# A change to a kernel

A Trainium2 kernel in raw Bass. Each change is traced through the code before it is run; then its result is given, and at the end why.

## The inputs

From the reference program:

~~~python
D_MODEL = 1024
BATCH = 1
SEQ = 256
DEPTH = 2
CHUNK = 64
N_MIXERS = 2
N_ATTN_LAYERS = (DEPTH + 1) // 2
N_REC_LAYERS = DEPTH // 2
N_HEADS = 16
HEAD_DIM = D_MODEL // N_HEADS
LEFT_CHUNKS = 8
BAND_CHUNKS = LEFT_CHUNKS + 1
BAND = BAND_CHUNKS * CHUNK
MAX_REL_DIST = 128
N_REL = 2 * MAX_REL_DIST + 1
NEG_INF = -1e30
D_RNN = D_MODEL
N_RG_BLOCKS = 8
RG_BLOCK = D_RNN // N_RG_BLOCKS
CONV_WIDTH = 4
RG_C = 8.0
D_FF = 4 * D_MODEL
RMS_EPS = 1e-6
DEPTH_2 = 1
N_MEM = 256
EPS = 1e-6
GLA_HEADS = 4
GLA_DK = D_MODEL // (2 * GLA_HEADS)
GLA_DV = D_MODEL // GLA_HEADS
GLA_RANK = 16
GLA_GATE_NORM = 16.0
GLA_CHUNK = 64
DSA_HEADS = 8
DSA_KV_HEADS = 2
DSA_HD = D_MODEL // DSA_HEADS
IDX_HEADS = 8
IDX_DIM = 64
TOPK_MAX = 256
Q_BLOCK = 128
REL_BUCKETS = 32
REL_MAX_DIST = 128
X_HEADS = 4
X_HD = D_MODEL // X_HEADS
N_BRANCH = 3
W_IN_COLS = 11352
_drawn_inputs = setup_inputs
def setup_inputs(seed=0):
    out = dict(first_inputs(seed))
    for name, value in second_inputs(seed + 1).items():
        if name != "x":
            out[name + "_2"] = value
    return out
def setup_inputs(seed=0):
    import zlib
    import numpy as np
    out = dict(_drawn_inputs(seed))
    spreads = {}
    factors = {'rec_b_ga': 21.372,
     'rec_b_gx': 5.686,
     'g_mem_2': 8.0,
     'b_gla_a_2': 8.0,
     'g_gla_2': 8.0,
     'rel_bias_2': 6.223}
    for name, (base, spread) in spreads.items():
        noise = np.random.default_rng([zlib.crc32(name.encode()), seed]).standard_normal(out[name].shape)
        drawn = base * np.exp(spread * noise) if base else spread * noise
        out[name] = __import__('jax').numpy.asarray(drawn.astype(out[name].dtype))
    for name, factor in factors.items():
        out[name] = (out[name] * factor).astype(out[name].dtype)
    return out
~~~

## The kernel

This version passes the check below. Parts that the changes do not touch are left out, as marked.

~~~python
from contextlib import ExitStack
from math import log
import numpy as np
import concourse.bass as bass
from concourse import mybir
P = 128
S = 256
D = 1024
NC = D // P
F32 = mybir.dt.float32
F32R = mybir.dt.float32r
ALU = mybir.AluOpType
# ... lines 13 to 19 stand in the diff
GONE = -3e38
TAKEN = -3.4e38
LOGS = "natural_log_exp_and_others"
VEC = [("norm_mix", 16), ("norm_mlp", 16), ("norm_final", 8), ("rec_b_in", 16), ("rec_conv_w", 32),
# ... lines 24 to 28 left out
NV = sum(n for _, n in VEC)
# ... lines 30 to 46 left out
    out += [("xz", i) for i in range(4)] + [("tg", 0), ("tg", 1)]
    out += [("wg", 0), ("wg", 1), ("tg", 2), ("tg", 3), ("wg", 2), ("wg", 3)]
    return out + [("tx", i) for i in range(4)] + [("wx", i) for i in range(4)] + [("wf", i) for i in range(4)]
# ... lines 50 to 58 stand in the diff
ROWS_ADDED = {"wo": 0, "w2_0": 4, "rout": 8, "w2_1": 12}
ATTN_STEPS = [s for i in range(1, 4) for s in (("wk", i, 0), ("wk", i, 1), ("wq", i, 0), ("wq", i, 1))] + \
             [("wo", i, p) for i in range(3) for p in range(2)]
# ... lines 62 to 68 stand in the diff
    def wait_ge(self, sem, n):
        if n > self.passed.get(sem, 0):
            self.passed[sem] = n
            self.eng.wait_ge(sem, n)
def build(nc, A, out):
    ctx = ExitStack()
    def sem(name):
        return ctx.enter_context(nc.semaphore(name))
    raw_in = [sem(f"raw_in{i}") for i in range(RAW)]
    hi_cut, lo_cut, tile_used = sem("hi_cut"), sem("lo_cut"), sem("tile_used")
# ... lines 79 to 90 stand in the diff
    sp_log, sp_made = sem("sp_log"), sem("sp_made")
    exp_made, p_made, av_even, o_high = sem("exp_made"), sem("p_made"), sem("av_even"), sem("o_high")
    z_made, z_high, z_low = sem("z_made"), sem("z_high"), sem("z_low")
    xc_made, t_made = sem("xc_made"), sem("t_made")
    gi_made, a_made, aa_made, mass_made, root_made, drive_made = (
        sem("gi_made"), sem("a_made"), sem("aa_made"), sem("mass_made"), sem("root_made"), sem("drive_made"))
    y_made, hs_gated, g_high, g_low = sem("y_made"), sem("hs_gated"), sem("g_high"), sem("g_low")
    score_read, mask_made, both_made = sem("score_read"), sem("mask_made"), sem("both_made")
    w_made, sum_made, ep_made, en_made, kd_made = (
        sem("w_made"), sem("sum_made"), sem("ep_made"), sem("en_made"), sem("kd_made"))
    d_high, d_low, silu_made = sem("d_high"), sem("d_low"), sem("silu_made")
    gsq_made, gsq_added, gms_made = sem("gsq_made"), sem("gsq_added"), sem("gms_made")
    merged_made, cross_min = sem("merged_made"), sem("cross_min")
    pair_made, pair_high, pair_low = sem("pair_made"), sem("pair_high"), sem("pair_low")
    zx_made, ox_gated, ox_high, ox_low = sem("zx_made"), sem("ox_gated"), sem("ox_high"), sem("ox_low")
    f_high, f_low, res_made = sem("f_high"), sem("f_low"), sem("res_made")
    base = (nc.sbuf_base + 63) // 64 * 64
    top = [base]
    def region(n):
        at = top[0]
        top[0] += n
        assert top[0] <= nc.sbuf_usable_end, top[0]
        return at
    def place(name, off, free, dt=F32):
        return nc.alloc_sbuf_tensor_at(name, [P] + list(free), dt, offset=off)
# ... lines 116 to 118 left out
    raw = [place(f"raw_{i}", o_raw + i * 8192, [TILE]) for i in range(RAW)]
    lo = [place(f"lo_{i}", o_raw + i * 8192, [TILE], F32R) for i in range(RAW)]
    hi = [place(f"hi_{i}", o_hi + i * 8192, [TILE], F32R) for i in range(HIS)]
    def slot(name, i, free=(NC, S), dt=F32, off=0):
        return place(name, o_slot[i] + off, free, dt)
    def small(name, free, dt=F32):
# ... lines 125 to 127 left out
        return place(name, region((n + 31) // 32 * 32), free, dt)
    vec = small("vec", [NV])
    ones = small("ones", [P])
# ... lines 131 to 146 stand in the diff
    sp_ = small("sp_", [16])
# ... lines 148 to 164 stand in the diff
    mk, mv = slot("mk", 3), slot("mv", 4, [2, D])
    bo = slot("bo", 4, [D])
    zf = [slot(f"zf{i}", 5, [S], off=1024 * i) for i in range(4)]
    zr = [slot(f"zr{i}", 6, [S], off=1024 * i) for i in range(4)]
# ... lines 169 to 186 left out
    T2 = slot("T2", 9, [8, 256])
# ... lines 188 to 205 left out
    res = slot("res", 9, [2, D])
    bank = [ctx.enter_context(nc.psum_tensor(f"bank{i}", [P, 512], F32)) for i in range(8)]
    def gain(name, j):
# ... lines 209 to 219 stand in the diff
        PE = nc.tensor
        p = Side(PE)
        fills, reads = [0] * 8, [0] * 8
        tiles_n, read_by = [0], {}
        def fill(key, b, read=None):
            if b in read_by:
                p.wait_ge(*read_by.pop(b))
            p.wait_ge(freed[b], reads[b])
            fills[b] += 1
            full[key], bank_of[key] = (filled[b], fills[b]), bank[b]
            if key[0] in ROWS_ADDED:
                read_by[b] = (h_added, ROWS_ADDED[key[0]] + b + 1)
            elif read:
                read_by[b] = read
            else:
                reads[b] += 1
                free[key] = (freed[b], reads[b])
            return filled[b]
# ... lines 238 to 268 left out
        def cols_as_ready(name, i, x, banks, split):
            t = T_OF[name, i]
            done = [fill((name, 2 * i + j), banks[j]) for j in range(2)]
# ... lines 272 to 278 left out
        def tokens(name, i, x, banks, ts=(0, 1), split=None):
            t = T_OF[name, i]
            c, part = i // 2, i % 2
            wh, wl = hi[t % HIS], lo[t % RAW]
            order = [(s_, k_) for s_ in ts for k_ in range(4)]
            if split:
                order.sort(key=lambda e: e[1])
            for s_, k_ in order:
                b = banks[s_]
                if part == 0 and k_ == 0:
                    fill((name, c, s_), b)
                if split:
                    p.wait_ge(x_low, low_at(split, 4 * part + k_))
                p.wait_ge(lo_cut, 2 * t + 1 + k_ // 2)
                w, r = slice(k_ * 512, (k_ + 1) * 512), slice(s_ * P, (s_ + 1) * P)
                kk = 4 * part + k_
                m = mm3(bank[b][:, :], x[0][:, kk, r], x[1][:, kk, r], wh[:, w], wl[:, w],
                        part == 0 and k_ == 0, part == 1 and k_ == 3)
                if part and k_ == 3:
                    m.then_inc(filled[b], 1)
            if ts[-1] == 1:
                if part:
                    tile_end[t] = full[name, c, 1]
                else:
                    used(t, m)
        def rows(name, i, n, xh_, xl_, cs=(0, 1)):
# ... lines 305 to 324 left out
        def total(name, first):
            done = fill(("sum", name), 6)
            order = [6, "acc", 7]
            for j in order:
                if j == "acc":
                    p.wait_ge(sq_added, first + 5)
                    PE.matmul(bank[6][:, 0:S], ones[:, :], sq[3][:, :], start=False, stop=False)
                    continue
                p.wait_ge(sq_made, 8 * (first // 5) + j + 1)
                m = PE.matmul(bank[6][:, 0:S], ones[:, :], sq[j % 3][:, :], start=j == 6, stop=j == 7)
            m.then_inc(done, 1)
        def scores(qT, kT, b, key):
            done = fill(key, b)
# ... lines 338 to 340 left out
        def turn(n, blocks):
            p.wait_ge(p_made, n + 1)
            done = fill(("turn", n), 5)
            for src, dst in blocks:
                m = PE.transpose(bank[5][:, dst:dst + P], L[n % 2][:, src:src + P], ident[:, :])
            m.then_inc(done, 1)
# ... lines 347 to 350 left out
        def turned(name, src, c, ready, banks, read):
            p.wait_ge(*ready)
            for m_ in range(2):
                b = banks[m_]
                done = fill(("turned", name, 2 * c + m_), b, read[m_])
# ... lines 356 to 358 left out
                m.then_inc(done, 1)
        def turned_x(name, src, ready, n0):
            for c in range(2):
# ... lines 362 to 380 stand in the diff
        for i in range(18):
            name, a, b = ATTN_STEPS[i]
            if name == "wo":
                p.wait_ge(freed[7], free["av", 2 * a + 1][1])
                rows("wo", a, 4, oh[:, 2 * a:2 * a + 2, :], ol[:, 2 * a:2 * a + 2, :], (b,))
            else:
# ... lines 387 to 394 stand in the diff
                r = (n % 2) * 64
                if n % 2 == 0:
                    done = fill(("av", n // 2), 7)
                m = weigh(n, bank[7][r:r + 64, 0:S], v, n * 64, n * 64 + 64)
# ... lines 399 to 404 stand in the diff
            p.wait_ge(x_low, low_at("mem", NC - 1))
            half("mk", fill_i, 0, M2, 7)
            turned_x(f"mlp{n}", h, h_added, 8 * n)
# ... lines 408 to 421 left out
        def gates(n):
            p.wait_ge(xc_made, n + 1)
            p.wait_ge(gatew_in, 16)
            for m, b in ((0, 6 * (1 - n % 2)), (1, 7 - 6 * (n % 2))):
                done = fill(("gate", n, m), b)
# ... lines 427 to 451 left out
        done = fill(("iw", 0), 6)
# ... lines 453 to 465 left out
        for j in range(2):
            done = fill(("dv", j), 4 + j)
# ... lines 468 to 480 left out
        def decay_sum(n):
            b = 6 + n % 2
            p.wait_ge(cm_in, 48)
            done = fill(("ga", n), b)
# ... lines 485 to 495 left out
        for i in range(10):
# ... lines 497 to 502 left out
            if i >= 2:
# ... lines 504 to 506 left out
                done = fill(("dav", n), 7)
# ... lines 508 to 512 left out
        def g_first(n):
            p.wait_ge(kd_made, n + 1)
            done = fill(("gat", n), 0)
# ... lines 516 to 519 left out
            done = fill(("gkt", n), 1)
# ... lines 521 to 523 left out
        def g_states(n):
            p.wait_ge(*free["gkt", n])
            fill(("gu", n, 0), 2)
            done = fill(("gu", n, 1), 3)
# ... lines 528 to 534 left out
        def g_second(n):
            p.wait_ge(*free["gat", n])
            p.wait_ge(*free["gu", n, 0])
            for m_ in range(2):
                done = fill(("go", 2 * n + m_), m_)
# ... lines 540 to 546 left out
                m.then_inc(done, 1)
        def g_third(n):
            p.wait_ge(gsq_added, n + 1)
            done = fill(("gms", n), 1)
            PE.matmul(bank[1][:, 0:S], ones[:, :], sq[2][:, :], start=True, stop=True).then_inc(done, 1)
# ... lines 552 to 554 left out
        for n in range(4):
# ... lines 556 to 558 left out
                g_third(n - 1)
            g_states(n)
            tokens("wd", n, Y, (6, 7))
# ... lines 562 to 568 stand in the diff
                if name == "tg":
                    tokens("tg", a, X, (2, 3), (b,))
                else:
                    half(name, a, b, X2, (2, 3)[b])
            if i < 4:
                p.wait_ge(*free["xq", 2 * i + 1])
                done = fill(("s", 24 + i), 4)
# ... lines 576 to 579 left out
                m.then_inc(done, 1)
            if i >= 2:
                n = i - 2
                p.wait_ge(*free["turn", 24 + n])
                for m_ in range(2):
                    b = 6 + m_
                    done = fill(("xo", 2 * n + m_), b)
# ... lines 587 to 614 left out
    def act():
        ACTE = nc.scalar
        a = Side(ACTE)
        cut, steps, order, squared = [0], [0], [], [0]
# ... lines 619 to 621 left out
        def own():
            a.wait_ge(a_step, steps[0])
        def hi_to(n):
            while cut[0] < min(n, 2 * TILES):
                g = cut[0]
# ... lines 627 to 633 stand in the diff
            hi_to(2 * (T_OF[name, i] + HIS))
        def at_half(name, i, j):
            hi_to(2 * (T_OF[name, i] + HIS - 1) + j + 1)
        def copy(dst, key, scale=1.0, func=ACT.Copy, **kw):
            a.wait_ge(*full[key])
            ACTE.activation(dst, bank_of[key][:, 0:S], func, scale=scale, **kw).then_inc(free[key][0], 1)
# ... lines 640 to 646 stand in the diff
            bt_at[key] = n
            a.wait_ge(*full[key])
            if n >= BT:
                a.wait_ge(*free[order[n - BT]])
            ACTE.activation(bt[n % BT][:, :], bank_of[key][:, S:2 * S], func, scale=scale, **kw).then_inc(bt_made, 1)
        def square(name, src, j):
            if name == "mem" and j < 3:
                a.wait_ge(*full["sum", "mix0"])
            first = 8 if name == "mem" else 0
            if j == 0:
                ACTE.activation(sq[3][:, :], src[:, 0, :], ACT.Square).then_inc(sq_made, 1)
                return
            if j > 3:
                a.wait_ge(sq_added, 5 * (first // 8) + j - 3)
            ACTE.activation(sq[j % 3][:, :], src[:, j, :], ACT.Square).then_inc(sq_made, 1)
        def inverse_root(name):
            a.wait_ge(eps_set, 1)
# ... lines 664 to 676 stand in the diff
            if n >= 2:
                a.wait_ge(ssq_made, n - 1)
            ACTE.activation(junk[n % 2][:, :], src, ACT.Square, accum_out=nst[:, o:o + 1]).then_inc(ssq_made, 1)
        def squares(name, src, n0, at):
            for n in range(4):
                s_, r = half_of(n % 2, n // 2)
                a.wait_ge(n0[0], n0[1] + n + 1)
                o = NST[name] + at + 2 * s_ + n // 2
                square_sum(src[:, s_, r], o)
        def token_rstd(a0, n, dst, scale, m):
# ... lines 687 to 689 left out
            ACTE.activation(nst[:, dst:dst + n], nst[:, a0:a0 + n], ACT.Exp, scale=-0.5).then_inc(tok_rstd, 1)
        def x_highs(name, vec_name, g0):
            for j in range(NC):
                key = ("turned", name, j // 2)
                a.wait_ge(*full[key])
                ACTE.activation(xh[:, j, :], bank_of[key][:, (j % 2) * S:(j % 2 + 1) * S], ACT.Identity,
                                scale=gain(vec_name, g0 + j)).then_inc(x_high, 1)
        def soft(n, tiles):
            Lb, s_ = L[n % 2], stat[:, n % 16, :]
            for m, (c, e) in enumerate(tiles):
                i = ACTE.activation(Lb[:, c:e], Lb[:, c:e], ACT.Exp, scale=-1.0, bias=s_[:, m:m + 1], accum_out=s_[:, 2 + m:3 + m])
            i.then_inc(exp_made, 1)
        def turned(n, width):
# ... lines 703 to 730 stand in the diff
        at_tile("wq", 0)
        for j in range(2):
            second("wq", j, scale=0.125)
        for i in range(18):
# ... lines 735 to 744 left out
            if n >= 0 and n % 2:
                a.wait_ge(*full["av", n // 2])
                ACTE.activation(oh[:, n // 2, :], bank[7][:, 0:S], ACT.Copy).then_inc(o_high, 1)
            if 1 <= i <= 16:
                n = i - 1
                if n >= 2 and n % 2:
                    a.wait_ge(*full["av", n // 2 - 1])
# ... lines 752 to 758 stand in the diff
            squares(name, h, (h_added, 8 * n), 0)
            at_tile("mk", m)
            second("mk", 2 * m)
            x_highs(name, "norm_mlp", 8 * n)
            second("mk", 2 * m + 1)
            for i in range(17):
                if i < 16:
# ... lines 766 to 768 left out
                    for j in range(2):
                        c = 2 * i + j
                        a.wait_ge(z_made, 32 * n + c + 1)
                        if i >= 3:
                            a.wait_ge(*tile_end[T_OF[f"w2_{n}", i - 3]])
                        ACTE.activation(zh[i % 3][:, j, :], zf[c % 4][:, :], ACT.Copy).then_inc(z_high, 1)
# ... lines 775 to 779 left out
        at_tile("mk", 1)
# ... lines 781 to 829 left out
        at_tile("mk", 2)
# ... lines 831 to 847 left out
        at_tile("mv", 1)
# ... lines 849 to 855 left out
        def kept(name, i, scale=1.0):
# ... lines 857 to 879 left out
            at_tile("mv", i)
# ... lines 881 to 956 left out
        def gate(name, c, dst, before=None):
# ... lines 958 to 1017 left out
        def f_highs(c):
            for b in (2 * c, 2 * c + 1):
                key = ("turned", "merged", b)
# ... lines 1021 to 1031 left out
        for s_ in range(2):
# ... lines 1033 to 1037 left out
    def dve():
        DVE = nc.vector
        d = Side(DVE)
        cut, steps = [0], [0]
# ... lines 1042 to 1044 left out
        def own():
            d.wait_ge(v_step, steps[0])
        def lo_to(n):
            while cut[0] < min(n, 2 * TILES):
                g = cut[0]
                u_, c = g // 2, slice((g % 2) * HALF, (g % 2 + 1) * HALF)
                d.wait_ge(hi_cut, g + 1)
                DVE.tensor_tensor(lo[u_ % RAW][:, c], raw[u_ % RAW][:, c], hi[u_ % HIS][:, c].bitcast(F32),
                                  ALU.subtract).then_inc(lo_cut, 1)
                cut[0] += 1
        def at_tile(name, i):
# ... lines 1056 to 1064 stand in the diff
            if scale is None:
# ... lines 1066 to 1085 stand in the diff
                DVE.scalar_tensor_tensor(out=xl[:, j, :], in0=bank_of["turned", name, j // 2][:, (j % 2) * S:(j % 2 + 1) * S],
                                         scalar=gain(vec_name, g0 + j), in1=xh[:, j, :].bitcast(F32),
                                         op0=ALU.mult, op1=ALU.subtract).then_inc(x_low, 1)
        def add_rows(name, scale=None, after=None):
            for n in range(4):
                s_, r = half_of(n % 2, n // 2)
                d.wait_ge(*full[name, n])
                if scale is None:
                    DVE.tensor_tensor(h[:, s_, r], bank[n][:, :], h[:, s_, r], ALU.add).then_inc(h_added, 1)
                else:
                    DVE.scalar_tensor_tensor(out=h[:, s_, r], in0=bank[n][:, :], scalar=nst[:, scale + s_:scale + s_ + 1],
                                             in1=h[:, s_, r], op0=ALU.mult, op1=ALU.add).then_inc(h_added, 1)
# ... lines 1098 to 1107 left out
        def normed(src, at_):
            for n in range(4):
                s_, r = half_of(n % 2, n // 2)
                DVE.tensor_scalar(hn[:, s_, r], src[:, s_, r], nst[:, at_ + s_:at_ + s_ + 1], None, ALU.mult).then_inc(hn_made, 1)
        def soft(n, tiles):
            Lb, s_ = L[n % 2], stat[:, n % 16, :]
            d.wait_ge(exp_made, n + 1)
            step(DVE.reciprocal(s_[:, 4:6], s_[:, 2:4]))
            own()
            for m, (c, e) in enumerate(tiles):
# ... lines 1118 to 1134 stand in the diff
        d.wait_ge(sp_log, 1)
        step(DVE.tensor_tensor(z8[:, 32:40], z8[:, 8:16], z8[:, 24:32], ALU.add))
# ... lines 1137 to 1158 stand in the diff
        for j in range(2):
            joined(q[:, j, :], "wq", j, scale=0.125)
        for i in range(18):
            name, t, j = ATTN_STEPS[i]
            at_half(name, t, j)
            if name == "wk":
                joined(k[:, 2 * t + j, :], "wk", 2 * t + j)
            if name == "wq":
                joined(q[:, 2 * t + j, :], "wq", 2 * t + j, scale=0.125)
# ... lines 1168 to 1174 stand in the diff
                    x = DVE.tensor_tensor_reduce(out=Lb[:, c:e], in0=bank[4][:, c:e], in1=T[:, i, b0:256], scale=-1.0,
                                                 scalar=3.4e38, op0=ALU.add, op1=ALU.min, accum_out=s_[:, m:m + 1])
                x.then_inc(freed[4], 1)
                soft(i, TT)
            n = i - 2
            if n >= 0 and n % 2:
                b = n // 2
# ... lines 1182 to 1187 stand in the diff
            if n == 0:
                d.wait_ge(h_in, 16)
            else:
# ... lines 1191 to 1197 left out
            for i in range(17):
                if i < 16:
                    lo_to(2 * (T_OF[f"w1_{n}", i] + 2))
                    for j in range(2):
                        c = 2 * i + j
                        key = (f"w1_{n}", c)
# ... lines 1204 to 1309 left out
        for s_ in range(2):
# ... lines 1311 to 1313 left out
        def kept(dst, name, i, scale=None):
# ... lines 1315 to 1318 left out
        key = ("misc", 0)
# ... lines 1320 to 1342 left out
        def top8(r):
            src = sc if r == 0 else wk_
# ... lines 1345 to 1367 left out
            at_tile("mv", i)
# ... lines 1369 to 1414 left out
        for i in range(10):
# ... lines 1416 to 1423 left out
            if i < 8:
# ... lines 1425 to 1432 left out
                x.then_inc(freed[4], 1)
                soft(n, TT)
            n = i - 2
            if n >= 0:
# ... lines 1437 to 1442 left out
                DVE.tensor_tensor(tmp[n % 2][:, :], bank[7][:, 0:S], sz[:, n, :], ALU.mult).then_inc(freed[7], 1)
        d_split(7)
        for i in range(4):
            at_tile("gz", i)
# ... lines 1447 to 1452 stand in the diff
                              gmask[:, :].unsqueeze(1).to_broadcast([P, 2, P]), ALU.mult).then_inc(freed[0], 1)
        def g_states(n):
            d.wait_ge(*full["gu", n, 1])
# ... lines 1456 to 1459 left out
            DVE.scalar_tensor_tensor(out=st[1][:, :], in0=st[0][:, :], scalar=dec[:, n, 1:2], in1=bank[3][:, 0:256],
                                     op0=ALU.mult, op1=ALU.add).then_inc(freed[3], 1)
            d.wait_ge(*free["gu", n, 1])
            DVE.scalar_tensor_tensor(out=st[2][:, :], in0=st[1][:, :], scalar=dec[:, n, 2:3], in1=bank[2][:, 256:512],
                                     op0=ALU.mult, op1=ALU.add).then_inc(freed[2], 1)
# ... lines 1465 to 1573 left out
        for s_ in range(2):
# ... lines 1575 to 1578 left out
            DVE.tensor_tensor(nst[:, p0 + 4 + s_:p0 + 5 + s_], nst[:, p0 + 2 * s_:p0 + 2 * s_ + 1],
                              nst[:, p0 + 2 * s_ + 1:p0 + 2 * s_ + 2], ALU.add).then_inc(ms_made, 1)
# ... lines 1581 to 1583 left out
            for c in range(2):
                _, r = half_of(s_, c)
                DVE.scalar_tensor_tensor(out=res[:, s_, r], in0=res[:, s_, r], scalar=nst[:, p0 + 8 + s_:p0 + 9 + s_], in1=h[:, s_, r],
                                         op0=ALU.mult, op1=ALU.add).then_inc(res_made, 1)
    def pool():
        POOL = nc.gpsimd
        g = Side(POOL)
        def sums(n0):
            for j in range(1, 6):
                g.wait_ge(sq_made, 8 * n0 + j + 1)
# ... lines 1594 to 1621 stand in the diff
        for n in range(NC):
            g.wait_ge(a_made, n + 1)
            POOL.tensor_tensor(sqs[n // 4][:, n % 4, :], rg[:, n, :], rg[:, n, :], ALU.mult).then_inc(aa_made, 1)
        for n in range(NC):
# ... lines 1626 to 1637 stand in the diff
            for c, e, b0 in ((0, 256, 0), (256, 384, 128)):
                x = POOL.tensor_tensor(both[i % 2][:, c:e], T2[:, i, b0:256], sc[:, c:e], ALU.add)
            x.then_inc(both_made, 1)
        for n in range(4):
# ... lines 1642 to 1644 left out
            POOL.tensor_tensor(sq[2][:, :], sq[0][:, :], sq[1][:, :], ALU.add).then_inc(gsq_added, 1)
    def sp():
        SP = nc.sync
        s = Side(SP)
        def load(u_):
            name, i = PLAN[u_]
# ... lines 1651 to 1671 stand in the diff
                SP.dma_start(bo[:, :], bass.AP(A["bo"].tensor, 0, [[0, P], [1, D]])).then_inc(bo_in, 16)
            if u_ == T_OF["w1_1", 8]:
                SP.dma_start(gF[:, :], bass.AP(A["gF"].tensor, 0, [[0, P], [1, D]])).then_inc(gf_in, 16)
            if u_ == T_OF["wf", 0]:
                s.wait_ge(ox_gated, 4)
                SP.dma_start(gP[:, :], bass.AP(A["gP"].tensor, 0, [[0, P], [1, D]])).then_inc(gp_in, 16)
        for n in range(4):
            s_, r = half_of(n // 2, n % 2)
            s.wait_ge(res_made, n + 1)
            SP.dma_start(out[s_ * P:(s_ + 1) * P, r], res[:, s_, r]).then_inc(out_done, 16)
# ... lines 1682 to 1688 left out
def bucket(d):
    if d < 16:
        return d
# ... lines 1692 to 1713 stand in the diff
    return np.ascontiguousarray(w.reshape(2, 4, P, 2, 512).transpose(3, 0, 2, 1, 4)).reshape(-1, P, TILE)
def by_rows(w):
    return np.ascontiguousarray(w.reshape(-1, 2, P, D).transpose(0, 2, 1, 3)).reshape(-1, P, TILE)
def feature(x):
    return np.ascontiguousarray(x.T.reshape(NC, P, S).transpose(1, 0, 2))
def kernel(**inputs):
# ... lines 1720 to 1726 left out
    arrays = {
# ... lines 1728 to 1733 left out
        "mk": by_cols(a["w_mem_kv_2"][0][:, :D]), "mv": by_quads(a["w_mem_kv_2"][0][:, D:]), "xz": by_cols(xz),
        "tx": by_quads(tx), "wx": by_quads(a["w_x_out_2"][0]), "wf": by_rows(a["w_o_2"][0]),
        "x": a["x"][0], "bo": a["rec_b_o"], "gF": a["norm_final"].reshape(1, D), "gP": a["g_post_2"],
# ... lines 1737 to 1748 stand in the diff
    return r.results[0]["out_0"].reshape(1, S, D)
~~~

## The check

Each version is built for the chip and then run in the instruction-level simulator with its race detector on. The run must end, and the outputs must be finite and agree with the reference within bounds. A version can fail by a data race, a semaphore race, a deadlock, NaN or inf, wrong values, a read of memory that it has not written, or a refusal by the build. The simulator fills memory that was never written with NaN and refuses most reads of bytes that still belong to an earlier tile.

## Change 1, to the kernel above

~~~diff
--- before.py
+++ after.py
@@ -13,7 +13,6 @@
 ACT = mybir.ActivationFunctionType
 AX = mybir.AxisListType.X
 RAW, HIS, BT = 5, 3, 3
-PITCH, COPIES = 383, 32
 TILE = 2048
 HALF = TILE // 2
 NEG = -1e30
@@ -50,9 +49,7 @@
 PLAN = plan()
 TILES = len(PLAN)
 T_OF = {key: t for t, key in enumerate(PLAN)}
-GROUPS = [(0, 1), (1, 2), (2, 4), (4, 6), (6, 8)]
-GROUP_OF = [0, 1, 2, 2, 3, 3, 4, 4]
-SPLITS = {"mix0": 5, "mem": 5, "mlp0": 8, "mix1": 8, "mlp1": 8, "pre": 8}
+SPLITS = ["mix0", "mem", "mlp0", "mix1", "mlp1", "pre"]
 TT = [(0, 256), (256, 384)]
 CAUSAL = [(256, 0), (0, 128), (128, 256)]
 CROSS = [(256, 0), (0, 128), (384, 256), (128, 384)]
@@ -62,7 +59,7 @@
 DSA_STEPS = [("dq", 3, 0), ("dq", 3, 1)] + [("xq", i, j) for i in range(4) for j in range(2)]
 CROSS_STEPS = [[("xz", 1, 0)], [("xz", 1, 1)], [("xz", 2, 0), ("xz", 2, 1)], [("xz", 3, 0), ("xz", 3, 1)],
                [("tg", 0, 0)], [("tg", 0, 1)]]
-NST = {"mlp0": 0, "mix1": 10, "mlp1": 20, "final": 30, "post": 50}
+NST = {"mlp0": 0, "mix1": 10, "mlp1": 20, "final": 30, "post": 50, "mix0": 60, "mem": 62}
 class Side:
     def __init__(self, eng):
         self.eng, self.passed = eng, {}
@@ -79,12 +76,15 @@
     filled = [sem(f"filled{b}") for b in range(8)]
     freed = [sem(f"freed{b}") for b in range(8)]
     x_in = [sem(f"x_in{i}") for i in range(4)]
-    ones_in, vec_in, consts_in, mem_in, h_in = sem("ones_in"), sem("vec_in"), sem("consts_in"), sem("mem_in"), sem("h_in")
+    ones_in, vec_in, ident_in, gmask_in, mem_in, h_in = (
+        sem("ones_in"), sem("vec_in"), sem("ident_in"), sem("gmask_in"), sem("mem_in"), sem("h_in"))
     gatew_in, cm_in, out_done = sem("gatew_in"), sem("cm_in"), sem("out_done")
     bo_in, gf_in, gp_in, bo_added = sem("bo_in"), sem("gf_in"), sem("gp_in"), sem("bo_added")
-    tab_out, tab2_out, toep_in, toep2_in, toep_cut = sem("tab_out"), sem("tab2_out"), sem("toep_in"), sem("toep2_in"), sem("toep_cut")
+    toep_in, toep2_in, toep_cut = [sem(f"toep_in{i}") for i in range(4)], sem("toep2_in"), sem("toep_cut")
+    first_in, warm_set, kq_scaled, mk_scaled, tok_made = (
+        [sem(f"first_in{i}") for i in range(4)], sem("warm_set"), sem("kq_scaled"), sem("mk_scaled"), sem("tok_made"))
     eps_set, v_step, a_step = sem("eps_set"), sem("v_step"), sem("a_step")
-    gained, scaled, x_high, x_low = sem("gained"), sem("scaled"), sem("x_high"), sem("x_low")
+    x_high, x_low = sem("x_high"), sem("x_low")
     sq_made, sq_added, rstd_made = sem("sq_made"), sem("sq_added"), sem("rstd_made")
     h_added, ssq_made, ms_made, tok_rstd, hn_made = sem("h_added"), sem("ssq_made"), sem("ms_made"), sem("tok_rstd"), sem("hn_made")
     u_scaled, h_normed, bt_made = sem("u_scaled"), sem("h_normed"), sem("bt_made")
@@ -131,16 +131,16 @@
     ident = small("ident", [P])
     gmask = small("gmask", [P])
     o_sq = region(4 * 1024)
+    o_tmp = region(5 * 1024)
     sq = [place(f"sq{i}", o_sq + 1024 * i, [S]) for i in range(4)]
+    junk2 = place("junk2", o_tmp, [2, P])
     junk = [place(f"junk{i}", o_sq + 2048 * i, [512]) for i in range(2)]
     L = [small(f"L{i}", [512]) for i in range(2)]
     PT = [small(f"PT{i}", [512]) for i in range(2)]
     o_bt = region(BT * 1024)
     bt = [place(f"bt{i}", o_bt + 1024 * i, [S]) for i in range(BT)]
-    rms_t, rstd = place("rms_t", o_bt, [S]), place("rstd", o_bt + 1024, [S])
     stat = small("stat", [16, 8])
     nst = small("nst", [64])
-    o_tmp = region(5 * 1024)
     tmp = [place(f"tmp{i}", o_tmp + 1024 * i, [S]) for i in range(5)]
     epsc = small("epsc", [1])
     dec = small("dec", [4, 4])
@@ -148,17 +148,14 @@
     h = slot("h", 0, [2, D])
     X2 = slot("X2", 1, [NC, 2, S], F32R)
     xh, xl = X2[:, :, 0, :], X2[:, :, 1, :]
-    hx, hg = slot("hx", 3), slot("hg", 4)
-    relT = slot("relT", 14, [2, 16])
-    selA = slot("selA", 14, [2, 384], off=256)
-    selB = slot("selB", 14, [384], off=3584)
-    relB = slot("relB", 14, [8], off=5120)
-    mem, mg = slot("mem", 6), slot("mg", 10)
+    hx, warm = slot("hx", 3), slot("warm", 4, [512])
+    rms_t = slot("rms_t", 4, [S], off=6144)
+    rstd = {"mix0": slot("rstd_x", 4, [S], off=4096), "mem": slot("rstd_mem", 4, [S], off=5120)}
+    mem = slot("mem", 14)
     M2 = slot("M2", 12, [NC, 2, S], F32R)
     mh, ml = M2[:, :, 0, :], M2[:, :, 1, :]
     q, k, v = slot("q", 5), slot("k", 6), slot("v", 7, [2, D])
     oh, ol = slot("oh", 10, dt=F32R), slot("ol", 11, dt=F32R)
-    tabA, tabB = slot("tabA", 11, [384]), slot("tabB", 11, [384], off=2048)
     T = slot("T", 8, [16, 256])
     gw = slot("gw", 14, [2, NC, P])
     both = [place(f"both{i}", o_tmp + 2048 + 1536 * i, [384]) for i in range(2)]
@@ -209,11 +206,7 @@
         return vec[:, VCOL[name] + j:VCOL[name] + j + 1]
     full, free, bank_of, tile_end, bt_at = {}, {}, {}, {}, {}
     def low_at(name, k_):
-        before = 0
-        for n, steps in SPLITS.items():
-            if n == name:
-                return before + (GROUP_OF[k_] if steps == 5 else k_) + 1
-            before += steps
+        return NC * SPLITS.index(name) + k_ + 1
     def half_of(t, c):
         return t, slice(c * 512, (c + 1) * 512)
     def pe():
@@ -362,19 +355,16 @@
                 turned(name, src, c, (ready, n0 + 2 * c + 2), (2 * c, 2 * c + 1),
                        [(x_low, low_at(name, 4 * c + 1)), (x_low, low_at(name, 4 * c + 3))])
         X, M = (xh, xl), (mh, ml)
+        p.wait_ge(warm_set, 1)
+        for i in range(4):
+            PE.matmul(bank[7][:, :], warm[:, 0:P], warm[:, :], start=True, stop=True)
+        tokens("wv", 0, X, (4, 5), split="mix0")
+        tokens("wv", 1, X, (4, 5), split="mix0")
+        tokens("wv", 2, X, (0, 1))
         p.wait_ge(ones_in, 16)
         total("mix0", 0)
-        p.wait_ge(consts_in, 16 * 6)
-        done = fill(("tab", 0), 7)
-        PE.matmul(bank[7][0:16, 0:384], relT[:, 0, :], selA[:, 0, :], start=True, stop=False)
-        PE.matmul(bank[7][0:16, 0:384], relT[:, 1, :], selA[:, 1, :], start=False, stop=True).then_inc(done, 1)
-        done = fill(("tab", 1), 3)
-        PE.matmul(bank[3][0:8, 0:384], relB[0:32, :], selB[0:32, :], start=True, stop=True).then_inc(done, 1)
-        tokens("wv", 0, X, (4, 5), split="mix0")
-        tokens("wv", 1, X, (4, 5), split="mix0")
-        total("mem", 5)
-        tokens("wv", 2, X, (0, 1))
         tokens("wv", 3, X, (0, 1))
+        p.wait_ge(ident_in, 16)
         cols("wk", 0, X2, (4, 5))
         cols("wq", 0, X2, (2, 3))
         p.wait_ge(*free["wv", 1, 1])
@@ -387,8 +377,7 @@
                 half(name, a, b, X2, (6, 3)[b])
             if i < 16:
                 j, r = i // 2, (i % 2) * 64
-                p.wait_ge(*free["wk", j])
-                p.wait_ge(*free["wq", j])
+                p.wait_ge(kq_scaled, 4 * (j // 2) + 3 + j % 2)
                 scores(q[r:r + 64, j, :], k[r:r + 64, j, :], 4, ("s", i))
             if i >= 2:
                 n = i - 2
@@ -399,6 +388,7 @@
                 m.then_inc(done if n % 2 else av_even, 1)
             if 1 <= i <= 16:
                 turn(i - 1, CAUSAL)
+        total("mem", 5)
         p.wait_ge(*free["av", 7])
         rows("wo", 3, 4, oh[:, 6:8, :], ol[:, 6:8, :])
         def mlp(n, fill_i):
@@ -562,7 +552,7 @@
             g_second(n)
         cols("xz", 0, X2, (2, 3))
         g_third(3)
-        p.wait_ge(*free["mk", 7])
+        p.wait_ge(mk_scaled, 8)
         p.wait_ge(*free["mv", 1, 1])
         for i in range(6):
             for name, a, b in CROSS_STEPS[i]:
@@ -627,7 +617,10 @@
                 u_, c = g // 2, slice((g % 2) * HALF, (g % 2 + 1) * HALF)
                 if u_ >= HIS:
                     a.wait_ge(*tile_end[u_ - HIS])
-                a.wait_ge(raw_in[u_ % RAW], 16 * (u_ // RAW + 1))
+                if u_ < 2:
+                    a.wait_ge(first_in[g], 16)
+                else:
+                    a.wait_ge(raw_in[u_ % RAW], 16 * (u_ // RAW + (u_ % RAW >= 2)))
                 ACTE.activation(hi[u_ % HIS][:, c], raw[u_ % RAW][:, c], ACT.Copy).then_inc(hi_cut, 1)
                 cut[0] += 1
         def at_tile(name, i):
@@ -640,7 +633,14 @@
         def copy_tokens(dst, name, c):
             for s_ in range(2):
                 a.wait_ge(*full[name, c, s_])
-                ACTE.activation(dst[:, s_, c * 512:(c + 1) * 512], bank_of[name, c, s_][:, :], ACT.Copy).then_inc(free[name, c, s_][0], 1)
+                o, e = bank_of[name, c, s_][:, :], dst[:, s_, c * 512:(c + 1) * 512]
+                if name == "mv":
+                    a.wait_ge(tok_made, 2)
+                    a.wait_ge(mk_scaled, 8)
+                    i = ACTE.activation(e, o, ACT.Identity, scale=nst[:, NST["mem"] + s_:NST["mem"] + s_ + 1])
+                else:
+                    i = ACTE.activation(e, o, ACT.Copy)
+                i.then_inc(free[name, c, s_][0], 1)
         def second(*key, scale=1.0, func=ACT.Copy, **kw):
             n = len(order)
             order.append(key)
@@ -664,13 +664,9 @@
             a.wait_ge(*full["sum", name])
             ACTE.activation(rms_t[:, :], bank[6][:, 0:S], ACT.Ln, scale=1.0 / D, bias=epsc[:, 0:1]).then_inc(freed[6], 1)
             a.wait_ge(*free["sum", name])
-            ACTE.activation(rstd[:, :], rms_t[:, :], ACT.Exp, scale=-0.5).then_inc(rstd_made, 1)
-        def highs(name, src, dst, mid=None):
-            for g, (c, e) in enumerate(GROUPS):
-                a.wait_ge(scaled, 5 * ("mix0", "mem").index(name) + g + 1)
-                ACTE.activation(dst[:, c:e, :], src[:, c:e, :], ACT.Copy).then_inc(x_high, 1)
-                if g == 1 and mid:
-                    hi_to(mid)
+            ACTE.activation(rstd[name][:, :], rms_t[:, :], ACT.Exp, scale=-0.5).then_inc(rstd_made, 1)
+        def high(src, dst, gain_name, j):
+            ACTE.activation(dst[:, j, :], src[:, j, :], ACT.Identity, scale=gain(gain_name, j)).then_inc(x_high, 1)
         def square_sum(src, o):
             n = squared[0]
             squared[0] += 1
@@ -703,28 +699,28 @@
             a.wait_ge(*full["turn", n])
             ACTE.activation(PT[n % 2][:, 0:width], bank[5][:, 0:width], ACT.Copy).then_inc(freed[5], 1)
         ACTE.preload_act_table_set(LOGS)
+        a.wait_ge(vec_in, 16)
         for j in range(NC):
             a.wait_ge(x_in[j // 2], 16)
+            high(hx, xh, "norm_mix", j)
+            if j % 2:
+                hi_to(j // 2 + 1)
+        for j in range(NC):
             square("mix0", hx, j)
-        hi_to(1)
-        inverse_root("mix0")
-        highs("mix0", hg, xh, 2)
         z8 = tmp[3]
         step(ACTE.activation(z8[:, 0:8], vec[:, VCOL["rec_a_param"]:VCOL["rec_a_param"] + 8], ACT.Abs))
         own()
         step(ACTE.activation(z8[:, 16:24], z8[:, 0:8], ACT.Exp, scale=-1.0))
         own()
         ACTE.activation(z8[:, 24:32], z8[:, 16:24], ACT.Ln, bias=1.0).then_inc(sp_log, 1)
-        hi_to(4)
         at_tile("wv", 0)
+        at_tile("wv", 1)
+        at_tile("wv", 2)
+        inverse_root("mix0")
+        at_tile("wv", 3)
         a.wait_ge(mem_in, 16)
         for j in range(NC):
-            square("mem", mem, j)
-        at_tile("wv", 1)
-        at_tile("wv", 2)
-        inverse_root("mem")
-        highs("mem", mg, mh)
-        at_tile("wv", 3)
+            high(mem, mh, "g_mem_2", j)
         at_tile("wk", 0)
         for j in range(2):
             second("wk", j)
@@ -752,7 +748,10 @@
                 elif n >= 2:
                     a.wait_ge(av_even, n // 2)
                 turned(n, 384)
+            if 8 <= i < 16:
+                square("mem", mem, i - 8)
         at_tile("wo", 3)
+        inverse_root("mem")
         def mlp(n, m):
             name = f"mlp{n}"
             ACTE.preload_act_table_set(LOGS)
@@ -1056,9 +1055,6 @@
             lo_to(2 * (T_OF[name, i] + HIS - 1))
         def at_half(name, i, j):
             lo_to(2 * (T_OF[name, i] + 1) + j + 1)
-        def gains(src, name, g0, dst):
-            for j in range(NC):
-                DVE.tensor_scalar(dst[:, j, :], src[:, j, :], gain(name, g0 + j), None, ALU.mult).then_inc(gained, 1)
         def joined(dst, *key, scale=None):
             d.wait_ge(bt_made, bt_at[key] + 1)
             first, rest = bank_of[key][:, 0:S], bt[bt_at[key] % BT][:, :]
@@ -1066,20 +1062,18 @@
                 DVE.tensor_tensor(dst, first, rest, ALU.add).then_inc(free[key][0], 1)
             else:
                 DVE.scalar_tensor_tensor(out=dst, in0=first, scalar=scale, in1=rest, op0=ALU.mult, op1=ALU.add).then_inc(free[key][0], 1)
-        def lows(split, src, dst_h, dst_l, gained_at, mid=None):
-            def product(g):
-                c, e = GROUPS[g]
-                d.wait_ge(gained, gained_at + e)
-                DVE.tensor_tensor(src[:, c:e, :], src[:, c:e, :], rstd[:, :].unsqueeze(1).to_broadcast([P, e - c, S]),
-                                  ALU.mult).then_inc(scaled, 1)
-            product(0)
-            for g, (c, e) in enumerate(GROUPS):
-                if g + 1 < len(GROUPS):
-                    product(g + 1)
-                d.wait_ge(x_high, low_at(split, c))
-                DVE.tensor_tensor(dst_l[:, c:e, :], src[:, c:e, :], dst_h[:, c:e, :].bitcast(F32), ALU.subtract).then_inc(x_low, 1)
-                if g == 1 and mid:
-                    lo_to(mid)
+        def split_low(split, src, dst_h, dst_l, gain_name, j):
+            d.wait_ge(x_high, low_at(split, j))
+            DVE.scalar_tensor_tensor(out=dst_l[:, j, :], in0=src[:, j, :], scalar=gain(gain_name, j), in1=dst_h[:, j, :].bitcast(F32),
+                                     op0=ALU.mult, op1=ALU.subtract).then_inc(x_low, 1)
+        def by_token(name, n):
+            d.wait_ge(rstd_made, n)
+            d.wait_ge(ident_in, 16)
+            for s_ in range(2):
+                o = NST[name] + s_
+                x = DVE.tensor_tensor_reduce(out=junk2[:, s_, :], in0=rstd[name][:, s_ * P:(s_ + 1) * P], in1=ident[:, :], scale=1.0,
+                                             scalar=0.0, op0=ALU.mult, op1=ALU.add, accum_out=nst[:, o:o + 1])
+            x.then_inc(tok_made, 1)
         def x_lows(name, vec_name, g0):
             for j in range(NC):
                 d.wait_ge(x_high, low_at(name, j | 1))
@@ -1118,17 +1112,12 @@
                 i = DVE.tensor_scalar(Lb[:, c:e], Lb[:, c:e], s_[:, 4 + m:5 + m], None, ALU.mult)
             i.then_inc(p_made, 1)
         DVE.memset(epsc[:, :], 1e-6).then_inc(eps_set, 1)
+        DVE.memset(warm[:, :], 0.0).then_inc(warm_set, 1)
         d.wait_ge(vec_in, 16)
         for j in range(NC):
-            d.wait_ge(x_in[j // 2], 16)
-            DVE.tensor_scalar(hg[:, j, :], hx[:, j, :], gain("norm_mix", j), None, ALU.mult).then_inc(gained, 1)
-        lo_to(1)
-        d.wait_ge(rstd_made, 1)
-        lows("mix0", hg, xh, xl, 0, 2)
-        d.wait_ge(*full["tab", 0])
-        DVE.tensor_copy(tabA[0:16, :], bank[7][0:16, 0:384]).then_inc(freed[7], 1)
-        d.wait_ge(*full["tab", 1])
-        DVE.tensor_copy(tabB[0:8, :], bank[3][0:8, 0:384]).then_inc(freed[3], 1)
+            split_low("mix0", hx, xh, xl, "norm_mix", j)
+            if j % 2:
+                lo_to(j // 2 + 1)
         z8 = tmp[3]
         step(DVE.tensor_scalar(z8[:, 8:16], vec[:, VCOL["rec_a_param"]:VCOL["rec_a_param"] + 8], -1.0, 0.0, ALU.mult, ALU.max))
         own()
@@ -1137,22 +1126,21 @@
         own()
         DVE.tensor_scalar(sp_[:, 0:8], z8[:, 32:40], 8.0, None, ALU.mult)
         DVE.tensor_scalar(sp_[:, 8:16], z8[:, 32:40], -8.0, None, ALU.mult).then_inc(sp_made, 1)
-        lo_to(4)
         def to_v(c):
             for s_ in range(2):
                 d.wait_ge(*full["wv", c, s_])
-                DVE.tensor_copy(v[:, s_, c * 512:(c + 1) * 512], bank_of["wv", c, s_][:, :]).then_inc(free["wv", c, s_][0], 1)
-        lo_to(2 * (T_OF["wv", 0] + 3))
-        d.wait_ge(mem_in, 16)
-        gains(mem, "g_mem_2", 0, mg)
+                DVE.tensor_scalar(v[:, s_, c * 512:(c + 1) * 512], bank_of["wv", c, s_][:, :], nst[:, NST["mix0"] + s_:NST["mix0"] + s_ + 1],
+                                  None, ALU.mult).then_inc(free["wv", c, s_][0], 1)
         at_tile("wv", 1)
+        at_tile("wv", 2)
+        by_token("mix0", 1)
+        at_tile("wv", 3)
+        d.wait_ge(tok_made, 1)
         to_v(0)
-        at_tile("wv", 2)
-        lo_to(2 * (T_OF["wv", 2] + 3))
-        d.wait_ge(rstd_made, 2)
-        lows("mem", mg, mh, ml, 8)
+        at_tile("wk", 0)
         to_v(1)
-        at_tile("wk", 0)
+        for j in range(NC):
+            split_low("mem", mem, mh, ml, "g_mem_2", j)
         for j in range(2):
             joined(k[:, j, :], "wk", j)
         at_tile("wq", 0)
@@ -1168,7 +1156,7 @@
             if i < 16:
                 Lb, s_ = L[i % 2], stat[:, i % 16, :]
                 d.wait_ge(*full["s", i])
-                d.wait_ge(toep_cut, 1)
+                d.wait_ge(toep_cut, i // 4 + 1)
                 if i >= 2:
                     d.wait_ge(*full["turn", i - 2])
                 for m, (c, e, b0) in enumerate([(0, 256, 0), (256, 384, 128)]):
@@ -1182,6 +1170,7 @@
                 d.wait_ge(o_high, b + 1)
                 DVE.tensor_tensor(ol[:, b, :], bank[7][:, 0:S], oh[:, b, :].bitcast(F32), ALU.subtract).then_inc(freed[7], 1)
         lo_to(2 * (T_OF["wo", 3] + 2))
+        by_token("mem", 2)
         def mlp(n, m, src_name):
             name = f"mlp{n}"
             lo_to(2 * (T_OF["mk", m] + 2))
@@ -1447,6 +1436,7 @@
             kept(sz, "gz", i)
         def g_first(n):
             d.wait_ge(*full["gat", n])
+            d.wait_ge(gmask_in, 16)
             if n >= 2:
                 d.wait_ge(*full["go", 2 * n - 3])
             DVE.tensor_tensor(at[n % 2][:, :, :], bank[0][:, 0:S].rearrange("p (a b) -> p a b", a=2),
@@ -1594,28 +1584,29 @@
                 if j > 1:
                     g.wait_ge(sq_added, 5 * n0 + j - 1)
                 POOL.tensor_tensor(sq[3][:, :], sq[3][:, :], sq[j % 3][:, :], ALU.add).then_inc(sq_added, 1)
-        def toeplitz(dst, row, n, landed):
-            for b in range(0, P, COPIES):
-                POOL.dma_start(dst[b:b + COPIES, :, :],
-                               bass.AP(A["scratch"].tensor, row * COPIES * PITCH + P - 1 - b,
-                                       [[PITCH - 1, COPIES], [COPIES * PITCH, n], [1, 256]])).then_inc(landed, 16)
+        def by_rows(dst, name, j, norm, n, done):
+            g.wait_ge(*free[name, j])
+            g.wait_ge(rstd_made, n)
+            POOL.tensor_tensor(dst[:, j, :], dst[:, j, :], rstd[norm][:, :], ALU.mult).then_inc(done, 1)
         sums(0)
-        for n0, n, tab, key, landed in ((0, 16, tabA, 0, tab_out), (16, 8, tabB, 1, tab2_out)):
-            g.wait_ge(*free["tab", key])
-            POOL.dma_start(bass.AP(A["scratch"].tensor, n0 * COPIES * PITCH, [[COPIES * PITCH, n], [PITCH, COPIES], [1, PITCH]]),
-                           tab[0:n, 0:PITCH].unsqueeze(1).to_broadcast([n, COPIES, PITCH])).then_inc(landed, 16)
+        for i in range(4):
+            for name, dst in (("wk", k), ("wq", q)):
+                for j in range(2):
+                    by_rows(dst, name, 2 * i + j, "mix0", 1, kq_scaled)
+            g.wait_ge(toep_in[i], 16)
+            POOL.memset(T[0:64, 4 * i:4 * i + 4, 192:256], NEG).then_inc(toep_cut, 1)
         sums(1)
-        g.wait_ge(tab_out, 16)
-        toeplitz(T, 0, 16, toep_in)
-        g.wait_ge(tab2_out, 16)
-        g.wait_ge(toep_in, 64)
-        POOL.memset(T[0:64, :, 192:256], NEG).then_inc(toep_cut, 1)
-        g.wait_ge(x_high, low_at("mem", NC - 1))
+        g.wait_ge(x_low, low_at("mem", NC - 1))
+        g.wait_ge(sq_made, 16)
         POOL.dma_start(gw[:, :, :, :], A["gatew"]).then_inc(gatew_in, 16)
+        for j in range(2):
+            by_rows(mk, "mk", j, "mem", 2, mk_scaled)
         g.wait_ge(bo_in, 16)
         g.wait_ge(hn_made, 4)
         g.wait_ge(ssq_made, 8)
         POOL.tensor_tensor(h[:, :, :], h[:, :, :], bo[:, :].unsqueeze(1).to_broadcast([P, 2, D]), ALU.add).then_inc(bo_added, 1)
+        for j in range(2, 4):
+            by_rows(mk, "mk", j, "mem", 2, mk_scaled)
         for n in range(NC):
             g.wait_ge(*free["gate", n, 1])
             POOL.tensor_tensor(ig[:, n, :], ig[:, n, :], xc[:, n, :], ALU.mult).then_inc(gi_made, 1)
@@ -1626,12 +1617,14 @@
             g.wait_ge(root_made, n // 2 + 1)
             g.wait_ge(gi_made, n + 1)
             POOL.tensor_tensor(ig[:, n, :], tt[:, n, :], ig[:, n, :], ALU.mult).then_inc(drive_made, 1)
+        for j in range(4, 8):
+            by_rows(mk, "mk", j, "mem", 2, mk_scaled)
         g.wait_ge(x_low, low_at("pre", NC - 1))
         g.wait_ge(h_normed, 2)
-        toeplitz(T2, 16, 8, toep2_in)
+        POOL.dma_start(T2[:, :, :], A["T2"]).then_inc(toep2_in, 16)
         g.wait_ge(mask_made, 1)
         g.wait_ge(kd_made, 4)
-        g.wait_ge(toep2_in, 64)
+        g.wait_ge(toep2_in, 16)
         for i in range(8):
             if i >= 2:
                 g.wait_ge(*free["s", 16 + i - 2])
@@ -1651,21 +1644,27 @@
             if u_ >= RAW:
                 s.wait_ge(*tile_end[u_ - RAW])
             SP.dma_start(raw[u_ % RAW][:, :], A[name][i]).then_inc(raw_in[u_ % RAW], 16)
+        def piece(j):
+            SP.dma_start(hx[:, 2 * j:2 * j + 2, :], A["xT"][:, 2 * j:2 * j + 2, :]).then_inc(x_in[j], 16)
+        def half_tile(g_):
+            u_, c = g_ // 2, slice(g_ % 2 * HALF, (g_ % 2 + 1) * HALF)
+            SP.dma_start(raw[u_][:, c], A["wv"][u_][:, c]).then_inc(first_in[g_], 16)
+        SP.dma_start(vec[:, :], A["vec"]).then_inc(vec_in, 16)
         for j in range(4):
-            SP.dma_start(hx[:, 2 * j:2 * j + 2, :], A["xT"][:, 2 * j:2 * j + 2, :]).then_inc(x_in[j], 16)
+            piece(j)
+            half_tile(j)
+        load(2)
         SP.dma_start(ones[:, :], A["ones"]).then_inc(ones_in, 16)
-        SP.dma_start(vec[:, :], A["vec"]).then_inc(vec_in, 16)
-        load(0)
-        SP.dma_start(ident[:, :], A["ident"]).then_inc(consts_in, 16)
-        SP.dma_start(relT[:, :, :], A["relT"]).then_inc(consts_in, 16)
-        SP.dma_start(selA[:, :, :], A["selA"]).then_inc(consts_in, 16)
-        SP.dma_start(selB[0:32, :], A["selB"]).then_inc(consts_in, 16)
-        SP.dma_start(relB[0:32, :], A["rel_bias_2"]).then_inc(consts_in, 16)
-        SP.dma_start(gmask[:, :], A["gmask"]).then_inc(consts_in, 16)
-        load(1)
+        SP.dma_start(ident[:, :], A["ident"]).then_inc(ident_in, 16)
+        SP.dma_start(gmask[:, :], A["gmask"]).then_inc(gmask_in, 16)
+        load(3)
+        load(4)
         SP.dma_start(mem[:, :, :], A["memT"]).then_inc(mem_in, 16)
-        for u_ in range(2, TILES):
+        for u_ in range(5, TILES):
             load(u_)
+            if 5 <= u_ < 9:
+                i = u_ - 5
+                SP.dma_start(T[:, 4 * i:4 * i + 4, :], A["T"][:, 4 * i:4 * i + 4, :]).then_inc(toep_in[i], 16)
             if u_ == T_OF["wo", 0]:
                 SP.dma_start(h[:, :, :], A["x"].rearrange("(s p) d -> p s d", p=P)).then_inc(h_in, 16)
             if u_ == T_OF["w1_0", 8]:
@@ -1692,22 +1691,19 @@
     return min(31, 16 + int(log(d / 16) / log(8) * 16))
 def constants():
     f = np.float32
-    selA = np.zeros((P, 2, 384), f)
-    selB = np.zeros((32, 384), f)
-    for i in range(383):
-        n = min(max(255 - i, -128), 128) + 128 - 1
-        selA[n % P, n // P, i] = 1
-        selB[bucket(max(255 - i, 0)), i] = 1
     p, c = np.arange(P)[:, None], np.arange(384)[None, :]
     key = np.where(c < 256, c, c - 256)
     query = np.where(c < 256, p + P, p)
     s, t = np.arange(P)[:, None], np.arange(P)[None, :]
     return {
-        "selA": selA, "selB": selB, "ones": np.ones((P, P), f), "ident": np.eye(P, dtype=f),
+        "ones": np.ones((P, P), f), "ident": np.eye(P, dtype=f),
         "gmask": ((s <= t) & (s // 64 == t // 64)).astype(f),
         "reset": np.tile((np.arange(S) % 64 != 0).astype(f), (P, 1)),
         "cm": np.where(key > query, f(GONE), f(0)).astype(f),
     }
+def toeplitz(row_of, table):
+    rows = np.array([[row_of(p + P - c) for c in range(S)] for p in range(P)])
+    return np.ascontiguousarray(table[rows].transpose(0, 2, 1))
 def by_cols(w):
     return np.ascontiguousarray(w.reshape(NC, P, -1, 256).transpose(2, 1, 0, 3)).reshape(-1, P, TILE)
 def by_quads(w):
@@ -1737,12 +1733,12 @@
         "xT": feature(a["x"][0]), "memT": feature(a["mem_2"][0]),
         "gatew": np.ascontiguousarray(np.stack([a["rec_w_ga"][0], a["rec_w_gx"][0]]).transpose(2, 0, 1, 3)),
         "vec": np.ascontiguousarray(np.concatenate([a[n].reshape(-1, P) for n, _ in VEC]).T),
-        "relT": np.ascontiguousarray(a["attn_rel_bias"][0][:, 1:].T.reshape(2, P, 16).transpose(1, 0, 2)),
-        "rel_bias_2": a["rel_bias_2"], "w_gla_a_up_2": a["w_gla_a_up_2"], **constants(),
+        "T": toeplitz(lambda d: min(max(d, -128), 128) + 128, a["attn_rel_bias"][0].T),
+        "T2": toeplitz(lambda d: bucket(max(d, 0)), a["rel_bias_2"]),
+        "w_gla_a_up_2": a["w_gla_a_up_2"], **constants(),
     }
     nc = _bacc.Bacc("TRN2", target_bir_lowering=False, num_devices=1)
     A = {n: nc.dram_tensor(f"in_{n}", v.shape, F32, kind="ExternalInput").ap() for n, v in arrays.items()}
-    A["scratch"] = nc.dram_tensor("scratch", (24, COPIES, PITCH), F32).ap()
     out = nc.dram_tensor("out_0", (S, D), F32, kind="ExternalOutput").ap()
     build(nc, A, out)
     r = _run(nc, [{f"in_{n}": v for n, v in arrays.items()}], core_ids=[0])
~~~

### Trace

1. The diff in order.
- PITCH, COPIES and GROUPS go. SPLITS becomes a list, and low_at becomes 8*index+k+1.
- NST gains mix0 at 60 and mem at 62.
- Semaphores: consts_in, tab_out, tab2_out, gained and scaled go. ident_in, gmask_in, toep_in[4], first_in[4], warm_set, kq_scaled, mk_scaled and tok_made come.
- Placement: junk2 at o_tmp. In slot 4, warm at 0, rstd_x at 4096, rstd_mem at 5120, rms_t at 6144. mem moves to slot 14.
- - PE: four warm matmuls in bank 7, table matmuls gone, wv 0 to 2 before the norm sum, total("mem") after the attention loop, new score and cross waits.
- ACT: first_in waits, high(), scaled mv copies, mem squares at i 8..15.
- DVE: split_low, by_token, scaled to_v, toep_cut i//4+1, gmask wait.
- Pool: by_rows scaling of k, q and mk, T cuts per group, T2 by one DMA.
- SP: half tiles for tiles 0 and 1, T in four DMAs. Host: toeplitz().

2. low_at. ACT increments x_high 8 times for mix0, then 8 for mem. DVE increments x_low in the same order. low_at("mem",7)=16 and low_at("mlp0",0)=17. `x_lows` waits on `j | 1`, which stays inside the eight. Consistent.

3. raw semaphores. Tiles 0 and 1 wait first_in[g] for g 0..3, one 16 each. Tile 2: 16*(0+1)=16 on raw_in[2], its first load. Tile 5: 16*(1+0)=16 on raw_in[0], whose first increment is load(5). Tile 7: 16*(1+1)=32 on raw_in[2], the second. Later tiles follow. The Trainium skill says only the full 16 means landed, and two DMAs in flight on one semaphore can fool a wait. Here load(u) first waits tile_end[u-5], so one is in flight per semaphore.

4. Start-up cycle? ACT does high j=0,1, hi half 0, and so on to half 3. DVE does split_low in step and lo_to(1..4). PE waits x_low and lo_cut up to 4 for wv 0 and 1. ACT at_tile("wv",0) reaches tile 2, "wv",1 tile 3 (tile_end[0]), "wv",2 tile 4 (tile_end[1]). DVE at "wv",1 reaches lo_cut 6 for PE's wv 2, and at "wv",2 it reaches 8 for wv 3. PE then runs total("mix0"), fed by ACT squares and Pool sums(0). inverse_root follows, by_token gets rstd_made 1, and ACT's at "wv",3 waits only tile_end[2]. No cycle. DVE reads hx only after x_high, which ACT raised after x_in.

5. Warm matmuls: operands from the DVE memset behind warm_set, 2048 bytes, output 512 fp32 in bank 7, exactly one bank. The next writer of bank 7 is "av", also PE, and its readers wait for its fill. The skill's PSUM page says matmuls complete in program order, so the unsignalled writes complete before the signalled one. The warm result is never read.

6. Token scale. rstd is the same on all partitions because ones matmul summed it. rstd[p, s*128+t]*ident[p,t] summed over t gives token s*128+p on partition p, stored in nst 60/61. `d.wait_ge(tok_made, 1)` precedes the to_v scalar read. The skill warns that an unguarded same-engine statistic is read stale; this wait guards it. The signal sits on the second reduce, while the first precedes it on the FIFO queue. Columns 60..63 fit in 64 and lie above post's highest printed column, 59.

7. k and q scaling. Pool order per group is wk 2i, wk 2i+1, wq 2i, wq 2i+1. For j=0 PE waits 3; j=1 waits 4; j=2 waits 7; j=7 waits 4*3+3+1=16. Each count includes both wk j and wq j. Pool waits free[...], raised by the DVE write of that slice. Operands are all SBUF, legal for Pool.

8. Could the T cuts stall the loop? At DVE i=4, toep_cut 2 needs wk and wq 2,3, joined at i=0..3. At i=8 it needs the joins of 4..7, and at i=12 those of 8..11. T pieces load after u=5..8, each needing tile_end[0..3]. T load i is waited on by Pool before its memset, so DVE sees landed and cut data. At PE i=4, kq_scaled 7 needs joins no later than i=2. It closes.

9. mem squares. j=0 overwrites sq[3]; `full["sum","mix0"]` comes with PE's last read. j=3 uses sq[0], idle since that sum. At i=12, j=4 waits sq_added 6 from sums(1), which is behind all four Pool groups. The last needs wq 7, joined at DVE i=11 after ACT's second() there; ACT has passed that point. Then total("mem") waits sq_made 16, reached at i=15, and bank 6 is released by wq joins. ACT's wo 3 prefetch waits on wo 2's tile at most. by_token("mem") follows. junk overlaps sq, but ACT waited for the mem sum before mlp squares.

10. Slot reuse. mem shares slot 14 with gw: Pool waits x_low 16, covering ACT high and DVE, and `sq_made, 16`, covering the squares. bo takes bytes 0..4095 of slot 4, clear of rstd_x and rstd_mem. mv takes all 8192 and overlaps rstd_mem: `a.wait_ge(mk_scaled, 8)` puts the ACT copy after the last Pool read. hx shares slot 3 with mk; its readers lie before the attention phase and mk comes after it.

11. mk_scaled totals 2+2+4=8. Could ACT wait for 8 before mk 7 exists? The PE ordering of mk 3 against the mv copies stands in left-out lines. The printed ACT order shows mk 1, mk 2, then mv 1, and mlp carries its own mk tile. Nothing printed makes a cycle. Pool's mk 2..3 scaling precedes the gates loop, and ACT handles mk 1 after the mlp definition, so this too shows no cycle. The mv scale read is behind `tok_made, 2`.

12. Tables. The old address gave index i=127-p+c and distance 255-i=128+p-c; the new row is p+P-c. The clamp +128 index equals the former -1 on a table sliced from 1. The shape is [128,16,256]. T2 uses bucket(max(d,0)) on 32x8, giving [128,8,256]. Pool waits toep2_in 16 for its single DMA. gmask has its own wait before DVE reads it. ident is awaited by PE and DVE.

13. Numerics: linear projections of the un-normalised x times rstd equal the former values up to rounding; q keeps 0.125 in both terms of joined. wv, wk and wq use mix0, mk and mv use mem, and all five are scaled.

14. Space: small placements are moved, not grown; rms_t and rstd move to slots. Semaphores grow by eight, against the 256 on the core, of which some are reserved.

15. Forecast: no printed line yields a race, stall or wrong factor. The riskiest new access is the mv copy over rstd_mem in slot 4, closed by `a.wait_ge(mk_scaled, 8)`. The residual risk is the unseen order around mk 3 and mv.

Verdict before the run: it passes the check (chance of passing: 85 in 100).

### Result

The version passed the check. It also gave the right result on a Trainium2 chip.

## Why change 1 passed

A near version failed with a data race:

~~~text
RaceCondition: Single-core race (core 0)
WRITE(mv_109) without proper synchronization with prior op READ(rstd_mem_96) which is Pool instruction #69, but this WRITE is only synchronized with Pool instructions through #65.
Prior Instruction I-10131 :  PL TensorTensor wait:S[freed6]>=16 out=[dt.float32@mk_108_set+1792:[[2048, 128], [1, 256]]] in=[dt.float32@mk_108_set+1792:[[2048, 128], [1, 256]], dt.float32@rstd_mem_96_set:[[256, 128], [1, 256]]] op=AluOpType.mult  update:S[mk_scaled]++1
[cut]
~~~

From that version to this one:

~~~diff
--- before.py
+++ after.py
@@ -637,4 +637,5 @@
                 if name == "mv":
                     a.wait_ge(tok_made, 2)
+                    a.wait_ge(mk_scaled, 8)
                     i = ACTE.activation(e, o, ACT.Identity, scale=nst[:, NST["mem"] + s_:NST["mem"] + s_ + 1])
                 else:
~~~

The easiest place to break is slot 4. The change puts `rstd_mem` there at byte offset 5120 (1024 bytes), and `mv`, `slot("mv", 4, [2, D])`, takes all 8192 bytes. Pool's `by_rows` reads `rstd[norm]` for each of the eight `mk` slices, late in its queue, while ACT fills `mv` through `copy_tokens`.

`a.wait_ge(tok_made, 2)` orders ACT only behind DVE's `by_token`, not behind Pool. The line that holds is `a.wait_ge(mk_scaled, 8)`. Pool increments `mk_scaled` 2+2+4 = 8 times, each on the multiply itself, so the eighth means the last read of `rstd_mem` is done.

The near version lacks just that line. Its message names WRITE(mv_109) against READ(rstd_mem_96), Pool instruction #69, with the write synchronised only through #65. The multiply addresses `mk` at element 1792 = 7·256, slice 7, the last one, and updates `mk_scaled`. The code shows that PE's own `p.wait_ge(mk_scaled, 8)` did not protect ACT's copies in that version.

The rule, from the message and the code: bytes may be overwritten only once the writer is ordered after their last reader on every other engine, in this kernel by a wait that covers it. The passing run also gave the right result on the chip. The near version's run on a chip is not run.

The trace in hindsight. Step 10 decided it: it found `mv` over `rstd_mem` and named `a.wait_ge(mk_scaled, 8)`, and step 11 counted the 8 correctly. Recounted and sound: the `kq_scaled` waits 3, 4, 7 and 16, `sq_added` 6 at i=12, the `raw_in` values 16, 16 and 32, and the growth of eight semaphores. Step 11 rested on left-out lines for the order of `mk` 3 and `mv`, and step 9 on the left-out plan for the `wo` tiles; the completed run settles that neither stalls. It also settles the numerics of step 13 within the check's bounds.

To carry over. When a change parks a small tensor inside a slot that a later, larger tensor reuses, list every engine that still reads it and check that the new writer waits for the last such read, not only for one engine's use.
